# A change to a kernel

A Trainium2 kernel in raw Bass. Each change is traced through the code before it is run; then its result is given, and at the end why.

## The inputs

From the reference program:

~~~python
D_MODEL = 1024
BATCH = 1
SEQ = 256
DEPTH = 1
N_MEM = 256
EPS = 1e-6
GLA_HEADS = 4
GLA_DK = D_MODEL // 16
GLA_DV = D_MODEL // 8
GLA_RANK = 16
GLA_GATE_NORMALIZER = 16.0
GLA_CHUNK = 64
MOBA_HEADS = 4
MOBA_DH = D_MODEL // 16
MOBA_BLOCK = 256
MOBA_TOPK = 3
MOBA_QBLOCK = 128
MEM_HEADS = 4
MEM_DH = D_MODEL // 16
GLA_QK_W = GLA_HEADS * GLA_DK
GLA_V_W = GLA_HEADS * GLA_DV
MOBA_W = MOBA_HEADS * MOBA_DH
MEM_W = MEM_HEADS * MEM_DH
D_MIX = GLA_V_W + MOBA_W + MEM_W
IN_SPLITS = (GLA_QK_W, GLA_QK_W, GLA_V_W, GLA_V_W, GLA_RANK, MOBA_W, MOBA_W, MOBA_W, MEM_W)
D_IN = sum(IN_SPLITS)
N_GROUPS = 4
EXPERTS_PER_GROUP = 8
N_EXPERTS = N_GROUPS * EXPERTS_PER_GROUP
MOE_TOPK = 2
MOE_FF = D_MODEL // 2
MOE_BLOCK = 128
DEPTH_2 = 2
HEAD_DIM = 64
N_EVEN = (DEPTH_2 + 1) // 2
N_ODD = DEPTH_2 // 2
A_HEADS = D_MODEL // (4 * HEAD_DIM)
B_HEADS = D_MODEL // (2 * HEAD_DIM)
IDX_HEADS = 8
IDX_DIM = 64
TOPK_MAX = 256
C_HEADS = D_MODEL // HEAD_DIM
C_KV_HEADS = C_HEADS // 4
def setup_inputs(seed=0):
    out = dict(first_inputs(seed))
    for name, value in second_inputs(seed + 1).items():
        if name != "x":
            out[name + "_2"] = value
    return out
def setup_inputs(seed=0):
    import zlib
    import numpy as np
    out = dict(_drawn_inputs(seed))
    spreads = {}
    factors = {'mem_norm_g': 8.0,
     'gla_out_norm_g': 3.13,
     'moba_q_norm_g': 6.432,
     'moba_k_norm_g': 5.605,
     'mem_q_norm_g': 8.0,
     'mem_k_norm_g': 8.0,
     'b_router_group': 8.0,
     'b_router_expert': 3.456,
     'norm_mix_2': 3.986,
     'norm_ffn_2': 7.991,
     'qn_a_2': 8.0,
     'kn_a_2': 8.0,
     'lam_q1_2': 4.741,
     'lam_k1_2': 4.222,
     'lam_q2_2': 8.0,
     'lam_k2_2': 8.0,
     'subln_a_2': 35.774,
     'qn_b_2': 8.0,
     'kn_b_2': 8.0,
     'qn_c_2': 44.858,
     'kn_c_2': 50.283,
     'sinks_c_2': 64.0}
    for name, (base, spread) in spreads.items():
        noise = np.random.default_rng([zlib.crc32(name.encode()), seed]).standard_normal(out[name].shape)
        drawn = base * np.exp(spread * noise) if base else spread * noise
        out[name] = jnp.asarray(drawn.astype(out[name].dtype))
    for name, factor in factors.items():
        out[name] = (out[name] * factor).astype(out[name].dtype)
    return out
~~~

## The kernel

This version passes the check below. Parts that the changes do not touch are left out, as marked.

~~~python
import numpy as np
import concourse.bass as bass
from concourse import mybir
from contextlib import ExitStack
FP = mybir.dt.float32
FR = mybir.dt.float32r
I32 = mybir.dt.int32
U32 = mybir.dt.uint32
ALU = mybir.AluOpType
ACT = mybir.ActivationFunctionType
AXX = mybir.AxisListType.X
NEG = -1.0e30
EPS = 1e-6
NS = 32
NR = 5
NX = 32
MR = 2
class Chain:
    def __init__(self, e, own):
        self.e, self.own, self.n, self.last = e, own, {}, None
    def __call__(self, op, *args, up=None, **kw):
        if self.last:
            self.e.wait_ge(*self.last)
        sem = up or self.own
        op(*args, **kw).then_inc(sem, 1)
        self.n[sem.name] = self.n.get(sem.name, 0) + 1
        self.last = (sem, self.n[sem.name])
class Count:
    def __init__(self):
        self.n = {}
    def next(self, sem, by=1):
        self.n[sem.name] = self.n.get(sem.name, 0) + by
# ... lines 33 to 35 left out
class Side:
# ... lines 37 to 50 left out
    def until(self, ev, *names):
        while any(n not in ev for n in names):
            self.go(1)
class Feed:
    def __init__(self, begin, side, use=None):
        self.begin, self.side, self.use, self.fed, self.then = begin, side, use, [], {}
    def __call__(self, i):
        self.begin(i)
        self.side.go(2)
        self.fed.append(i)
        if len(self.fed) > 2:
            self.one()
    def one(self):
        i = self.fed.pop(0)
        if self.use:
            self.use(i)
        if i in self.then:
            self.then.pop(i)()
    def drain(self):
        while self.fed:
            self.one()
    def product(self, i0, n, then):
        self.then[i0 + n - 1] = then
        for i in range(i0, i0 + n):
            self(i)
def pipeline(n, *stages):
    for t in range(n + max(lag for lag, _ in stages)):
        for lag, stage in stages:
            if 0 <= t - lag < n:
# ... lines 80 to 122 stand in the diff
        for q in range(n):
            self.feed(k, q)
    def out_loads(self, j):
        self.moe["wo", j] = [self.load("w", ("wo", j, u)) for u in range(2)]
    def out_proj(self, j):
        self.first["wo", j] = len(self.chunks)
# ... lines 129 to 196 stand in the diff
    ctx = ExitStack()
    with ctx:
        part = [ctx]
        def sb(name, shape, dt=FP):
            return part[0].enter_context(nc.sbuf_tensor(name, shape, dt))
# ... lines 202 to 205 left out
        def scope():
            if part[0] is not ctx:
                part[0].close()
            part[0] = ctx.enter_context(ExitStack())
        def sem(name):
            return ctx.enter_context(nc.semaphore(name))
        ring, ringR = both("ring", [128, NR, 4096])
# ... lines 213 to 215 left out
        sc = sb("sc", [128, 1024])
        ident = sb("ident", [128, 128])
        ones = sb("ones", [128, 128])
# ... lines 219 to 227 left out
        wgk = sb("wgk", [17, 256])
        rows = sb("rows", [1, 512])
        flag = sb("flag", [1, 1], I32)
# ... lines 231 to 237 stand in the diff
        iotI = sb("iotI", [128, 32], I32)
        lrT = sb("lrT", [17, 256])
        s4 = sb("s4", [128, 8, 8])
# ... lines 241 to 249 left out
        wo = sb("wo", [128, 2, 32])
        scI = sc[:, 768:1024].bitcast(I32)
# ... lines 252 to 269 left out
        ps = [ctx.enter_context(nc.psum_tensor(f"ps{i}", [128, 512], FP)) for i in range(8)]
# ... lines 271 to 280 left out
        s_hi, s_lo, s_use, s_half = sem("s_hi"), sem("s_lo"), sem("s_use"), sem("s_half")
        s_xd = sem("s_x_added")
        s_ev = sem("s_evacuated")
        s_wlrh, s_wlr, s_gqe, s_lrp, s_lr = [sem("s_" + n) for n in ("wlr_hi", "wlr_lo", "gqk", "lr_product", "lr")]
        s_hsq, s_hred, s_hd, s_ht, s_hv = [sem("s_head_" + n) for n in ("squared", "summed", "normed", "turned", "copied")]
        s_z, s_gt, s_ge, s_gp, s_gn, s_gl = [sem("s_gate_" + n) for n in ("z", "abs", "exp", "plus", "log", "log_sigmoid")]
        s_cu, s_cum, s_ke, s_ex1, s_exq, s_ex2, s_gT = [sem("s_" + n) for n in (
            "cum_product", "cum", "kend_exp", "exp_cum", "q_decayed", "exp_minus_cum", "k_decayed")]
        s_kt, s_kend, s_ds, s_sst, s_r = [sem("s_" + n) for n in ("kend_turned", "kend", "dstate", "state", "silu_r")]
        s_at0, s_gs, s_ga, s_gvp, s_go = [sem("s_gla_" + n) for n in ("zero", "scores", "masked", "values", "out")]
# ... lines 291 to 297 stand in the diff
            "logits", "logits_copied", "logits_turned", "read", "eg", "eg_exp", "w2", "w2_exp", "M", "rank", "flag")]
        s_sel, s_gx, s_xg = [sem("s_gather_" + n) for n in ("sel", "product", "out")]
        s_mm, s_si, s_mul, s_ht_, s_hid, s_y = [sem("s_moe_" + n) for n in (
            "slot", "silu", "hid", "turned", "copied", "y")]
# ... lines 302 to 304 left out
        s_rowlam, s_lamx, s_lam2, s_lamp, s_lam = [sem("s_lam_" + n) for n in ("dots", "exp", "row", "product", "lam")]
# ... lines 306 to 309 left out
        plan = make_plan()
        nload = len(plan.loads)
        m0, m1_ = plan.experts[0], plan.experts[-1]
        order, slot, before = list(range(NR)), [], {}
        last_in = {}
        for k in range(nload):
# ... lines 316 to 319 left out
            z = order.pop(0)
            order.append(z)
            slot.append(z)
            before[k] = last_in.get(z)
            last_in[z] = k
        landed, used = [], [0] * (NR + MR)
        for k, what in enumerate(plan.loads):
            used[slot[k]] += 32 if what[0] == "gu" else 16
            landed.append((s_w[slot[k]], used[slot[k]]))
        freed = {}
# ... lines 330 to 336 stand in the diff
            return ring[:, slot[k], :] if slot[k] < NR else more[:, slot[k] - NR, :]
        first = plan.first
        nch = plan.end
        def chunk(i, a, XF):
            k, q = plan.chunks[i]
            cut = lambda z: z.rearrange("p (a b) -> p a b", a=a)
            return (cut(ring[:, slot[k], 1024 * q:1024 * q + 1024]), cut(ringR[:, slot[k], 1024 * q:1024 * q + 1024]),
# ... lines 344 to 346 left out
        def source(name):
            w_in, We, Wo = A["w_in"][0], A["w_in_even_2"][0], A["w_in_odd_2"][0]
            at = {"gqk": (w_in, 0, 512), "mqk": (w_in, 1552, 512), "mkv": (A["w_mem_kv"][0], 0, 512),
                  "mvq": (w_in, 2064, 512), "gv": (w_in, 512, 512), "gr": (w_in, 1024, 512), "ak": (We, 512, 512),
                  "aq": (We, 0, 512), "av": (We, 1024, 512), "kvi": (We, 2048, 512), "tli": (We, 2504, 256),
                  "bq": (We, 1536, 512), "kvo": (Wo, 1024, 512), "q0": (Wo, 0, 512), "q1": (Wo, 512, 512)}
            if name in at:
                w, c0, n = at[name]
# ... lines 355 to 362 left out
        def rows_of(n, ap=None):
            a = at_[0]
            at_[0] += n
            row = sc[a - first_[0]:a - first_[0] + n, 128 * len(blocks):128 * len(blocks) + 128]
# ... lines 367 to 385 left out
        cnd = rows_of(8, r128(A["c_2"][0]))[0]
        def vec64(name):
            c, row = rows_of(1)
# ... lines 389 to 418 left out
        gv, gr, mqk, mvq = [two(R1[:, 1024 * i:1024 * i + 1024], 2) for i in range(4)]
# ... lines 420 to 423 left out
        at = two(R2[:, 2560:3072], 4)
# ... lines 425 to 428 left out
        ak, aq, av, bq, kvi = [two(R1c[:, 1024 * i:1024 * i + 1024], 2) for i in (1, 0, 2, 3, 4)]
# ... lines 430 to 443 left out
        qo, kvo, kk = two(R1c[:, 0:2048], 2), two(R1c[:, 2048:3072], 2), two(R1c[:, 3072:4096], 2)
# ... lines 445 to 509 left out
        def sync(sp):
            def load(k):
                what = plan.loads[k]
                if before[k] is not None:
                    sp.wait_ge(*freed[before[k]])
                elif slot[k] >= NR:
                    sp.wait_ge(s_hn0, 3)
                dst = place(k)
                if what[0] == "gu":
                    _, l, u = what
                    w = dst.rearrange("p (m c n) -> p m c n", m=2, c=8)
                    for m, name in enumerate(("ffn_gate_2", "ffn_up_2")):
                        sp.dma_start(w[:, m], nat(A[name][l], 0, 8, 256 * u, 256 * u + 256)).then_inc(s_w[slot[k]], 16)
                    return
                if what[0] == "ada":
                    _, l, i = what
                    src = nat(A["ada_w_2"][l], 0, 8, 512 * i, 512 * i + 512)
                elif what[0] == "moe":
                    _, name, g, q = what
                    w = A[name][0, 4 * g:4 * g + 4]
                    if name == "w_down":
                        src, dst = w[:, 128 * q:128 * q + 128, :].rearrange("e p n -> p e n"), dst.rearrange("p (e n) -> p e n", e=4)
                    else:
                        src = w.rearrange("e (p c) n -> p e c n", c=8)[:, :, 2 * q:2 * q + 2, :]
                        dst = dst.rearrange("p (e c n) -> p e c n", e=4, c=2)
                    sp.dma_start(dst, src).then_inc(s_w[slot[k]], 16)
                    return
                else:
                    src = source(what[1])
                dst = dst[:, 0:src.shape[1] * src.shape[2]].rearrange("p (a b) -> p a b", a=src.shape[1])
                sp.dma_start(dst, src).then_inc(s_w[slot[k]], 16)
            for row, ap in rows_first:
                sp.dma_start(row, ap).then_inc(s_rows0, 16)
# ... lines 543 to 573 left out
        def gpsimd(pool):
            G = Chain(pool, s_pool)
            side = Side()
            steps = lambda n: iter(range(n))
            G(pool.memset, ident[:, :], 0.0)
            G(pool.affine_select, out=ident[:, :], in_=ident[:, :], compare_op=ALU.not_equal, fill=1.0, base=0,
              pattern=[[-1, 128]], channel_multiplier=1)
            G(pool.memset, ones[:, :], 1.0, up=s_ident)
            G(pool.affine_select, out=gmask[:, :], in_=ones[:, :], compare_op=ALU.is_ge, fill=0.0, base=0,
              pattern=[[1, 128]], channel_multiplier=-1)
            G(pool.memset, gmask[0:64, 64:128], 0.0)
            G(pool.affine_select, out=strict[:, :], in_=ones[:, :], compare_op=ALU.is_ge, fill=0.0, base=-1,
              pattern=[[1, 128]], channel_multiplier=-1)
            G(pool.iota, scI, pattern=[[1, 256]], base=-128, channel_multiplier=-1, up=s_masks)
            pool.wait_ge(s_negcopy, 1)
            G(pool.affine_select, out=negd[:, :], in_=negd[:, :], compare_op=ALU.is_ge, fill=NEG, base=128,
              pattern=[[-1, 256]], channel_multiplier=1)
# ... lines 591 to 622 stand in the diff
                yield
            def indexer(a):
# ... lines 625 to 627 left out
                G(pool.affine_select, out=sco[:, 0:w], in_=sco[:, 0:w], compare_op=ALU.is_ge, fill=-3.0e38, base=128 * a,
# ... lines 629 to 631 left out
            def then_bq():
                yield from steps(4)
                ev.add("bT")
# ... lines 635 to 641 stand in the diff
            feed.drain()
            side.until(ev, "qk")
            attend(2, 2)
            side.add(steps(5))
# ... lines 646 to 669 stand in the diff
            C = Count()
            side, ev = Side(), set()
            steps = lambda n: iter(range(n))
            act_op = act.activation
            two4 = lambda z: z.rearrange("p (j n) -> p j n", j=4)
# ... lines 675 to 694 stand in the diff
                if i >= 3:
                    act.wait_ge(s_use, i - 2)
                copy(wh, w, up=s_hi)
                ada(("f", i))
            def evacuate(dst, bs, i):
                act.wait_ge(s_use, i + 1)
                for a in range(2):
                    copy(dst[:, a, :], ps[bs[a]][:, 0:dst.shape[2]], up=s_ev)
# ... lines 703 to 706 left out
            def norm(dst, src, ss, ready, junk=None):
                S(act_op, st[:, 250:251], ones[:, 0:1], ACT.Sqrt)
# ... lines 709 to 731 left out
            def attend(n, beside):
                at_n = attns[n]
                def scores(u):
                    side.go(beside)
                    if n == 3 and u == 4:
                        side.until(ev, "sel1")
                    ada(("u", n, u))
                def weights(u):
                    U, unit = at_n.u0 + u, at_n.units[u]
                    z, w = s4[:, U % 8, :], unit.nk + (unit.sink is not None)
                    for m in range(2):
                        pm = at_n.pb[:, U % 4, 257 * m:257 * m + w]
                        act.wait_ge(s_mx, 2 * U + m + 1)
                        S(act_op, pm, pm, ACT.Exp, bias=z[:, m:m + 1], scale=-1.0, accum_out=z[:, 2 + m:3 + m], up=s_ex)
                def copies(u):
                    U, w = at_n.u0 + u, 128 * at_n.units[u].blocks
                    act.wait_ge(s_tr, U + 1)
                    if U >= 2:
                        act.wait_ge(s_pv, all_values[U - 2])
                    copy(at_n.pT[:, U % 2, 0:w], ps[4 + U % 2][:, 0:w], up=s_cp)
                def fins(u):
                    unit = at_n.units[u]
                    if unit.last and unit.lam is None:
                        act.wait_ge(s_pv, at_n.pv[u])
                        copy(hH[:, unit.dst, unit.out], ps[6][:, unit.out], up=s_oh)
                pipeline(len(at_n.units), (4, copies), (5, fins), (1, weights), (0, scores))
# ... lines 758 to 766 left out
            def modulated(l, which, tb, *ready):
                norm(hn, x, st[:, 24:26], ready)
                for c in range(8):
                    tmp = RRc[:, 256 * (c % 4):256 * (c % 4) + 256]
                    if c % 2:
# ... lines 772 to 774 left out
                        S(act_op, tmp, ps[4 + c % 4][:, 0:256], ACT.Identity, bias=modc[:, l, which, c:c + 1],
                          scale=st[:, 96 + c:97 + c])
# ... lines 777 to 934 left out
            def ffn(l, tb, adds):
                def fin(u):
                    act.wait_ge(s_use, first["gu", l] + 4 * u + 4)
                    if l or u:
                        act.wait_ge(s_hf, 11 * l + u)
                    for i in range(2):
                        S(act_op, sc[:, 256 * i:256 * i + 256], ps[2 * ((u + 1) % 3) + i][:, 0:256], ACT.Silu, up=s_fs)
                    yield
                    act.wait_ge(s_fm, 2 * (11 * l + u) + 2)
                    copy(hfH[:, 2 * u:2 * u + 2, :], sc[:, 0:512].rearrange("p (k n) -> p k n", k=2), up=s_fh)
                    yield
                    ev.update({("hid", l, 2 * u), ("hid", l, 2 * u + 1)})
                def next_fin(u):
                    side.end()
                    side.add(fin(u))
                def use(i):
                    if i >= first["dn", l]:
                        side.until(ev, ("hid", l, i - first["dn", l]))
                feed = Feed(lambda i: begin(i, XFc), side, use)
                for u in range(11):
                    feed.then[first["gu", l] + 4 * u + 3] = lambda u=u: next_fin(u)
                for i in range(first["gu", l], first["dn", l] + 22):
# ... lines 957 to 964 stand in the diff
            def work_kvo():
                yield from headnorm(heads(kvo[:, :, 0:256]), 4)
# ... lines 967 to 970 left out
            feed = Feed(lambda i: begin(i, XFc), side)
            feed.then[first["kvo"] + 3] = ends("kvo", kvo, [0, 1], work_kvo())
            for i in range(4):
                if i == 2:
                    ada(("n", 1, 0))
                    modulated(1, 0, 48, [(s_xd, 10)], [(s_xd, 12)])
                feed(first["kvo"] + i)
            feed.product(first["q0"], 4, ends("q0", qo[:, :, 0:512], [2, 3], work_q(0)))
            feed.product(first["q1"], 4, ends("q1", qo[:, :, 512:1024], [4, 5], work_q(1)))
            feed.drain()
            side.until(ev, "qk0")
            attend(4, 1)
            ada(("o", 2))
            out_proj(2, 56, XFc, t4.end)
            ffn(1, 56, 16)
        @block.vector
        def vector(dve):
            V = Chain(dve, s_dve)
            C = Count()
            side, ev = Side(), set()
# ... lines 991 to 1002 stand in the diff
                          adac[l][j][:, 4 * u:4 * u + 4], ALU.add, up=s_modc)
            def begin(i, XF):
# ... lines 1005 to 1007 left out
                ada(("f", i))
            def root(var, n, up=None):
# ... lines 1010 to 1014 left out
                V(stt, out=q, in0=y, scalar=-0.5, in1=y, op0=ALU.mult, op1=ALU.mult)
                V(tt, q, q, var, ALU.mult)
                V(stt, out=var, in0=q, scalar=1.5, in1=y, op0=ALU.add, op1=ALU.mult, up=up)
# ... lines 1018 to 1057 left out
            def attend(n, beside):
                at_n = attns[n]
                def scores(u):
                    side.go(beside)
                    if n == 3 and u == 4:
                        side.until(ev, "sel1")
                    ada(("u", n, u))
                def weights(u):
                    U, unit = at_n.u0 + u, at_n.units[u]
                    z, nk, k = s4[:, U % 8, :], unit.nk, U % 4
                    if U >= 4:
                        dve.wait_ge(s_tr, U - 3)
                    if unit.sink is not None:
                        V(dve.tensor_copy, two(at_n.pb[:, k, :], 2)[:, :, nk:nk + 1], unit.sink.unsqueeze(2))
                    dve.wait_ge(s_sc, 2 * U + 2)
                    for m in range(2):
                        V(dve.tensor_tensor_reduce, at_n.pb[:, k, 257 * m:257 * m + nk], ps[2 * (U % 2) + m][:, 0:nk], unit.bias,
                          -unit.slopes[m], 3.0e38 if unit.sink is None else unit.sink[:, m:m + 1], ALU.add, ALU.min,
                          z[:, m:m + 1], up=s_mx)
                def norms(u):
                    U, unit = at_n.u0 + u, at_n.units[u]
                    z, p = s4[:, U % 8, :], two(at_n.pb[:, U % 4, :], 2)[:, :, 0:unit.nk]
                    dve.wait_ge(s_ex, 2 * U + 2)
                    V(dve.reciprocal, z[:, 4:6], z[:, 2:4])
                    if unit.lam is None:
                        V(tt, p, p, z[:, 4:6].unsqueeze(2).to_broadcast([128, 2, unit.nk]), ALU.mult, up=s_nm)
                    else:
                        V(tt, z[:, 5:6], z[:, 5:6], unit.lam, ALU.mult)
                        V(ts, p[:, 1], p[:, 1], z[:, 5:6], None, ALU.mult)
                        V(stt, out=p[:, 0], in0=p[:, 0], scalar=z[:, 4:5], in1=p[:, 1], op0=ALU.mult, op1=ALU.subtract, up=s_nm)
                def fins(u):
                    unit = at_n.units[u]
                    if unit.lam is not None:
                        dve.wait_ge(s_pv, at_n.pv[u])
                        V(dve.tensor_copy, mix[:, unit.a, 128 * unit.dst:128 * unit.dst + 128], ps[6][:, 0:128], up=s_fin)
                    elif unit.last:
# ... lines 1094 to 1100 stand in the diff
                    for c in range(4):
                        dve.wait_ge(*C.next(s_tH))
                        V(stt, out=hL[:, c, :], in0=ps[4 + c][:, 0:256], scalar=gc, in1=hH[:, c, :].bitcast(FP), op0=ALU.mult,
                          op1=ALU.subtract, up=s_tL)
                for c in range(8):
                    begin(first["wo", j] + c, XF)
            def add_x(gate, n, end):
                for a in range(2):
# ... lines 1109 to 1112 left out
                    if gate is not None and C.n.get("s_ada_gate"):
                        dve.wait_ge(*C.now(s_gate))
                    for d in range(2):
                        xs = x[:, a, 512 * d:512 * d + 512]
                        if gate is None:
# ... lines 1118 to 1172 left out
            def work_v():
# ... lines 1174 to 1176 left out
                for hp in range(2):
                    yield
                    for n in range(3):
# ... lines 1180 to 1183 left out
                        else:
                            V(stt, out=sst[:, hp, n, :], in0=sst[:, hp, n - 1, :], scalar=dec[:, 4 * hp + n:4 * hp + n + 1],
                              in1=p, op0=ALU.mult, op1=ALU.add, up=s_sst)
            feed = Feed(lambda i: begin(i, XF), side)
# ... lines 1188 to 1195 left out
            for a, b, g in ((0, 2, g_mbq), (2, 6, g_qa), (6, 10, g_qb), (10, 18, g_qc)):
                V(ts, qcol[:, a:b], qcol[:, a:b], g, None, ALU.mult)
# ... lines 1198 to 1204 stand in the diff
            feed.product(first["gr"], 4, lambda: None)
            feed.drain()
# ... lines 1207 to 1209 left out
            headturn(mqT, 2, g_meq, [4], scale=0.125)
            headturn(mkT, 2, g_mek, [6])
            def gla_scores(u):
# ... lines 1213 to 1217 left out
                V(dve.copy_predicated, at[:, u % 4, :], gmask[:, :].bitcast(U32), ps[u % 4][:, 0:128], up=s_ga)
            pipeline(8, (0, gla_scores))
            def head_norm128():
                q = sc[:, 0:512].rearrange("p (h d) -> p h d", d=128)
# ... lines 1222 to 1296 left out
            V(ts, wo[:, :, :], r_, float(NS), None, ALU.is_ge)
            V(tt, wo[:, :, :], wo[:, :, :], wt[:, :, :], ALU.mult)
            V(dve.tensor_reduce, st[:, 88:89], ps[6][:, 64:96], AXX, ALU.max)
            V(dve.tensor_copy, flag[0:1, 0:1], st[0:1, 88:89], up=s_flag)
            def select(g):
                for a in range(2):
                    br = rk[:, a, 4 * g:4 * g + 4].unsqueeze(2).to_broadcast([128, 4, 32])
                    V(tt, sel[:, g % 2, a], br, bi[:, 0:4, :], ALU.is_equal, up=s_sel)
            def gathered(g):
                for h in range(2):
                    dve.wait_ge(s_gx, 2 * g + h + 1)
                    V(tt, xg[:, g % 2, 4 * h:4 * h + 4, :], ps[6 + h][:, :].rearrange("p (c n) -> p c n", c=4),
                      g_ffn[:, 4 * h:4 * h + 4].unsqueeze(2).to_broadcast([128, 4, 128]), ALU.mult, up=s_xg)
            def scattered(g):
                for a in range(2):
                    for d in range(2):
                        xs = x[:, a, 512 * d:512 * d + 512]
                        dve.wait_ge(s_sx, 4 * g + 2 * a + d + 1)
# ... lines 1315 to 1321 stand in the diff
                bw = wt[:, a, :].unsqueeze(2).to_broadcast([128, 32, 32])
                br = rk[:, a, :].unsqueeze(2).to_broadcast([128, 32, 32])
                V(tt, slots_w, br, bi, ALU.is_equal)
# ... lines 1325 to 1377 left out
            def work_tli():
                dve.wait_ge(s_ev, 20)
# ... lines 1380 to 1441 left out
            def ffn(l, tb, n):
                def fin(u):
                    yield
                    tmp = two(sc[:, 0:512], 2)
                    for i in range(2):
                        dve.wait_ge(s_fs, 2 * (11 * l + u) + i + 1)
                        V(tt, tmp[:, i], tmp[:, i], ps[2 * ((u + 1) % 3) + i][:, 256:512], ALU.mult, up=s_fm)
                    yield
                    dve.wait_ge(s_fh, 11 * l + u + 1)
                    V(tt, hfL[:, 2 * u:2 * u + 2, :], tmp, hfH[:, 2 * u:2 * u + 2, :].bitcast(FP), ALU.subtract, up=s_hf)
                    ev.update({("hid", l, 2 * u), ("hid", l, 2 * u + 1)})
                def next_fin(u):
                    side.end()
                    side.add(fin(u))
                def use(i):
                    if i >= first["dn", l]:
                        side.until(ev, ("hid", l, i - first["dn", l]))
                feed = Feed(lambda i: begin(i, XFc), side, use)
                for u in range(11):
                    feed.then[first["gu", l] + 4 * u + 3] = lambda u=u: next_fin(u)
                for i in range(first["gu", l], first["dn", l] + 22):
                    if i == first["gu", l] + 2:
# ... lines 1464 to 1471 stand in the diff
            def work_kvo():
                yield from headnorm(heads(kvo[:, :, 0:256]), 4, st[:, 128:144], 1.0)
                for a in range(2):
                    for i in range(2):
                        o = kk[:, a, :].rearrange("p (h i d) -> p h i d", h=4, i=2)[:, :, i, :]
                        V(dve.tensor_copy, o, kvo[:, a, 0:256].rearrange("p (h d) -> p h d", d=64),
# ... lines 1478 to 1484 left out
            feed = Feed(lambda i: begin(i, XFc), side)
            feed.then[first["kvo"] + 3] = ends(work_kvo())
            for i in range(4):
                if i == 2:
                    add_x(gates[:, 0, 1, :], 3, first["kvo"])
# ... lines 1490 to 1496 left out
            attend(4, 1)
            ada(("o", 2))
            out_proj(2, None, hL_at, XFc)
            ffn(1, 56, 4)
            add_x(gates[:, 1, 1, :], 5, first["dn", 1] + 22)
        @block.tensor
        def tensor(pe):
# ... lines 1504 to 1506 left out
            free = {}
            def take(*banks):
                for b in banks:
                    if b in free:
                        pe.wait_ge(*free.pop(b))
            def mm(out, lhsT, rhs, start, stop):
                return pe.matmul(out, lhsT, rhs, start=start, stop=stop, skip_group_check=True)
            def tr(out, in_):
# ... lines 1515 to 1531 stand in the diff
                    else:
                        for n in range(4):
                            t = mm(ps[7][:, n:n + 1], acc[:, 128 * n:128 * n + 128], ones[:, 0:1], True, True)
                        t.then_inc(s_ac, 1)
                        free[7] = C.next(s_modc)
            def turn_rows(b):
                a, n = blocks[b]
                take(7)
                tr(ps[7][:, 0:n], sc[0:n, 128 * b:128 * b + 128]).then_inc(s_ct, 1)
                free[7] = (s_cols, b + 1)
            def turn(src, bs, lay=None):
                for c in range(8):
                    b = bs[c % len(bs)]
                    take(b)
# ... lines 1546 to 1548 left out
                    free[b] = C.next((s_rt1 if c % 2 else s_rt0) if lay else s_tL)
# ... lines 1550 to 1618 left out
            def attend(n, beside, ready):
                at_n = attns[n]
                def scores(u):
# ... lines 1622 to 1627 left out
                    for m in range(2):
                        b = 2 * (U % 2) + m
                        take(b)
                        mm(ps[b][:, 0:unit.nk], unit.q[m], unit.k[m], True, True).then_inc(s_sc, 1)
# ... lines 1632 to 1709 left out
            def work_v():
# ... lines 1711 to 1717 left out
                for hp in range(2):
                    yield
                    for n in range(3):
# ... lines 1721 to 1723 left out
                        pe.wait_ge(s_ev, 8)
# ... lines 1725 to 1805 left out
            mm(ps[6][:, 64:96], ones[:, :], M[:, 1, :], False, True).then_inc(s_rank, 1)
# ... lines 1807 to 1816 left out
            def up(g, m):
# ... lines 1818 to 1820 left out
                for q in range(4):
                    n = 12 * g + 4 * m + q
                    w = place(plan.experts[n]).rearrange("p (e c n) -> p e c n", e=4, c=2)
                    pe.wait_ge(*landed[plan.experts[n]])
# ... lines 1825 to 1839 left out
            def down(g):
# ... lines 1841 to 1850 left out
                for j in range(4):
                    n = 12 * g + 8 + j
                    w = place(plan.experts[n]).rearrange("p (e n) -> p e n", e=4)
                    pe.wait_ge(*landed[plan.experts[n]])
# ... lines 1855 to 1913 left out
            take(7)
            pe.wait_ge(s_lam2, 1)
            mm(ps[7][:, 0:1], ones[0:1, :], rows[0:1, 452:453], True, True)
            mm(ps[7][:, 1:17], ones[0:1, :], rows[0:1, 40:56], True, True).then_inc(s_lamp, 1)
            free[7] = (s_lam, 1)
            def work_ak():
                yield from steps(4)
            def work_aq():
                pe.wait_ge(s_hd, 4)
                headturn(ak, 4, [6, 7])
                yield from steps(5)
            def work_av():
                pe.wait_ge(s_hd, 5)
                headturn(aq, 4, [6, 7])
                ev.add("qk")
                yield
            def work_tli():
                yield
                headturn(kvi[:, :, 128:512], 3, [7])
                yield
                pe.wait_ge(s_ik, 1)
                headturn(tli[:, :, 56:184], 1, [7])
                headturn(ikd, 1, [7])
                yield
            def indexer(a):
                w = 128 * (a + 1)
                for hp in range(4):
                    take(7)
                    pe.wait_ge(s_hv, 12)
                    for i in range(2):
                        if i:
                            pe.wait_ge(s_ix, 8 * a + 2 * hp + 1)
                        mm(ps[7][:, w * i:w * i + w], iqT[64 * i:64 * i + 64, hp, 128 * a:128 * a + 128],
                           ikT[64 * i:64 * i + 64, 0, 0:w], True, True).then_inc(s_ix, 1)
                    free[7] = C.next(s_rl)
# ... lines 1949 to 1978 left out
            def ffn(l, tb, n):
# ... lines 1980 to 1985 left out
                def used(i):
# ... lines 1987 to 1999 left out
                    if q == 0:
                        take(*bs)
# ... lines 2002 to 2004 left out
                    for a in range(2):
                        for c in range(4):
                            for p, (x_, z) in enumerate(((hH, wh), (hL_ff, wh), (hH, wl))):
                                t = mm(ps[bs[a]][:, 256 * m:256 * m + 256], z[:, c, 128 * a:128 * a + 128],
                                       x_[:, 4 * ch + c, :], ch == 0 and c == 0 and p == 0, ch == 1 and c == 3 and p == 2)
                    t.then_inc(s_use, 1)
                    if q == 3:
                        for b in bs:
                            free[b] = C.next(s_fm)
                feed = Feed(begin, side, used)
                for u in range(11):
                    feed.then[first["gu", l] + 4 * u + 3] = lambda u=u: next_fin(u)
                for i in range(first["gu", l], first["dn", l] + 22):
# ... lines 2018 to 2025 stand in the diff
            def work_kvo():
                yield from steps(4)
# ... lines 2028 to 2034 left out
            feed = Feed(begin, side, use)
            for q in range(4):
                how[first["kvo"] + q] = ([0, 1], 512, q, q == 3, hH, hL_at, XFc, 40)
            feed.then[first["kvo"] + 3] = ends(work_kvo())
            for i in range(4):
                if i == 2:
                    ada(("n", 1, 0))
                    turn_hn(6)
                feed(first["kvo"] + i)
# ... lines 2044 to 2074 left out
~~~

## The check

Each version is built for the chip and then run in the instruction-level simulator with its race detector on. The run must end, and the outputs must be finite and agree with the reference within bounds. A version can fail by a data race, a semaphore race, a deadlock, NaN or inf, wrong values, a read of memory that it has not written, or a refusal by the build. The simulator fills memory that was never written with NaN and refuses most reads of bytes that still belong to an earlier tile. The race detector takes semaphore waits and drains, with what follows from them, as order. Queue order serves between TensorE's matmuls and transposes, except in the row-tile case below; on another engine it does not order a compute instruction's write after an earlier compute instruction's read, whatever the distance. It also counts as data races, when nothing orders them, two engines on one PSUM bank and 32-partition quadrant, reads included; two matmuls from different row tiles of one tiling mode into one bank and quadrant; and two Pool instructions in which different Q7 cores both read or both write the same 16 partitions, the cores being counted from each operand's start partition. A wait on an engine's compute instruction covers its earlier compute instructions. Most reads of SBUF or PSUM bytes last written under another tensor's name are refused, padding included.

## Change 1, to the kernel above

~~~diff
--- before.py
+++ after.py
@@ -80,43 +80,24 @@
                 stage(t - lag)
 class Plan:
     def __init__(self):
-        self.loads, self.ada_order, self.rows, self.closes = [], [], {}, {}
+        self.loads, self.ada_order, self.rows = [], [], {}
         self.chunks, self.first = [], {}
-        self.wdone = []
-        self.todo = [(l, i) for l in range(2) for i in range(12)]
-        self.at, self.unit, self.pending = 8, -1, []
-        self.rate = 0
+        self.pending = None
         self.moe, self.experts = {}, []
     def load(self, kind, *what):
         self.loads.append((kind, *what))
         return len(self.loads) - 1
     def feed(self, load, q):
-        i = len(self.chunks)
         self.chunks.append((load, q))
-        for _ in range(self.rate):
-            self.step(("f", i))
-    def step(self, point):
-        if self.at == 8:
-            if not self.todo:
-                return
-            l, i = self.todo.pop(0)
-            self.unit += 1
-            self.ada_order.append((l, i, self.load("ada", l, i)))
-            self.at = 0
-        self.rows.setdefault(point, []).append((self.unit, self.at))
-        if self.at == 7:
-            self.pending.append(self.unit)
-        self.at += 1
-        if self.at == 3:
-            self.close(point)
     def close(self, point):
-        if self.pending:
-            v = self.pending.pop(0)
-            self.rows.setdefault(point, []).append((v, "close"))
-    def until(self, left, point):
-        while len(self.todo) > left or self.at < 8:
-            self.step(point)
+        if self.pending is not None:
+            self.rows.setdefault(point, []).append((self.pending, "close"))
+            self.pending = None
+    def ada(self, point):
         self.close(point)
+        v = self.pending = len(self.ada_order)
+        self.ada_order.append((v // 12, v % 12, self.load("ada", v // 12, v % 12)))
+        self.rows.setdefault(point, []).append((v, "run"))
     def product(self, name, n, part=None):
         k = self.load("w", name)
         self.first[name] = len(self.chunks)
@@ -129,68 +110,64 @@
         for k in self.moe["wo", j]:
             for q in range(4):
                 self.feed(k, q)
-    def units(self, blk, n, rows, wo_at=None, j=None):
+    def units(self, blk, n, runs, wo_at=None, j=None):
         for u in range(n):
-            for _ in range(rows):
-                self.step(("u", blk, u))
+            if u in runs:
+                self.ada(("u", blk, u))
             if u == wo_at:
                 self.out_loads(j)
-    def ffn(self, l, left):
+    def ffn(self, l, first_runs, runs):
         self.first["gu", l] = len(self.chunks)
         for u in range(11):
             k = self.load("gu", l, u)
             for q in range(4):
-                self.rate = 1 if u or q > 1 else 0
                 if u == 0 and q == 2:
-                    self.until(left, ("n", l, 2))
+                    for _ in range(first_runs):
+                        self.ada(("n", l, 2))
+                    self.close(("n", l, 2))
                 self.feed(k, q)
         self.first["dn", l] = len(self.chunks)
         for u in range(6):
-            if u == 5:
-                self.rate = 0
-                self.until(12 - 12 * l, ("d", l))
             k = self.load("w", ("dn", l, u))
             for q in range(min(4, 22 - 4 * u)):
+                if 4 * u + q in runs:
+                    self.ada(("f", len(self.chunks)))
                 self.feed(k, q)
-        self.rate = 0
 def make_plan():
     p = Plan()
     for name in ("gqk", "mqk", "mkv"):
         p.product(name, 4)
-    p.rate = 1
     for name in ("mvq", "gv", "gr"):
         p.product(name, 4)
-    p.rate = 0
-    p.units(1, 8, 2, 2, 0)
-    p.until(20, ("o", 0))
+    p.units(1, 8, (0, 2, 4, 6), 2, 0)
+    p.close(("o", 0))
     p.out_proj(0)
     for g in range(NX // 4):
         for name in ("w_gate", "w_up", "w_down"):
             for q in range(4):
                 p.experts.append(p.load("moe", name, g, q))
-    p.rate = 1
     for name in ("ak", "aq", "av", "kvi"):
         p.product(name, 4)
     p.product("tli", 2)
     p.product("bq", 4)
-    p.rate = 0
-    p.units(2, 8, 1)
-    p.units(3, 8, 2, 0, 1)
+    p.units(2, 8, (0, 2, 4, 6))
+    p.units(3, 8, (0, 2, 4, 6), 2, 1)
     p.out_proj(1)
-    p.ffn(0, 14)
+    p.ffn(0, 2, (4, 10))
     k = p.load("w", "kvo")
     p.first["kvo"] = len(p.chunks)
     p.feed(k, 0)
     p.feed(k, 1)
-    p.until(8, ("n", 1, 0))
+    p.ada(("n", 1, 0))
+    p.ada(("n", 1, 0))
     p.feed(k, 2)
     p.feed(k, 3)
     p.product("q0", 4)
     p.product("q1", 4)
-    p.units(4, 16, 2, 6, 2)
-    p.until(6, ("o", 2))
+    p.units(4, 16, (2, 4, 6, 8, 10, 12), 8, 2)
+    p.close(("o", 2))
     p.out_proj(2)
-    p.ffn(1, 2)
+    p.ffn(1, 0, ())
     p.end = len(p.chunks)
     return p
 def build(nc, A, out_ap, dbg):
@@ -231,7 +208,8 @@
         modc = sb("modc", [128, 2, 4, 8])
         gates = sb("gates", [128, 2, 2, 1024])
         cs = sb("cs", [128, 8])
-        accs = [sc[:, 512:1024], sb("acc", [128, 512])[:, :]]
+        acc = sb("acc", [128, 512])
+        csr = sb("csr", [128, 8, 32])
         qcol = sb("qcol", [128, 18])
         zero = sb("zero", [128, 1])
         iot = sb("iot", [128, 32])
@@ -291,7 +269,7 @@
         s_gla = sem("s_gla")
         s_sc, s_mx, s_ex, s_nm, s_tr, s_cp, s_pv, s_oh, s_fin = [sem("s_attn_" + n) for n in (
             "scores", "max", "exp", "normed", "turned", "copied", "values", "out_hi", "out")]
-        s_csx, s_cs, s_arow, s_aadd, s_ac, s_gate, s_modc = [sem("s_ada_" + n) for n in ("cs_exp", "cs", "row", "add", "closed", "gate", "col")]
+        s_csx, s_cs, s_ar, s_acp, s_ac, s_gate, s_modc = [sem("s_ada_" + n) for n in ("cs_exp", "cs", "run", "copied", "closed", "gate", "col")]
         s_gc = sem("s_gc")
         s_rt0, s_rt1 = sem("s_router_turned_dve"), sem("s_router_turned_act")
         s_lgp, s_lgT, s_lgt, s_lg, s_eg, s_egx, s_w2, s_w2x, s_M, s_rank, s_flag = [sem("s_router_" + n) for n in (
@@ -330,7 +308,7 @@
         for i, (k, q) in enumerate(plan.chunks):
             freed[k] = (s_use, i + 1)
         for v, (_, _, k) in enumerate(plan.ada_order):
-            freed[k] = (s_aadd, 7 * v + 7)
+            freed[k] = (s_ar, v + 1)
         for m, k in enumerate(plan.experts):
             freed[k] = (s_mm, m + 1)
         def place(k):
@@ -591,32 +569,17 @@
             G(pool.affine_select, out=negw[:, :], in_=negd[:, :], compare_op=ALU.is_ge, fill=NEG, base=-1,
               pattern=[[1, 256]], channel_multiplier=-1)
             G(pool.iota, iotI[:, :], pattern=[[1, 32]], base=0, channel_multiplier=0, up=s_iota)
-            def ada(point):
-                for v, c in plan.rows.get(point, ()):
-                    if c == "close" or c == 0:
-                        continue
-                    k = plan.ada_order[v][2]
-                    pool.wait_ge(s_arow, 8 * v + c + 1)
-                    G(pool.tensor_tensor, accs[v % 2], accs[v % 2], ring[:, slot[k], 512 * c:512 * c + 512], ALU.add,
-                      up=s_aadd)
             def attend(n, beside):
                 for u in range(len(attns[n].units)):
                     side.go(beside)
                     if n == 3 and u == 4:
                         side.until(ev, "sel1")
-                    ada(("u", n, u))
             G(pool.memset, zero[:, :], 0.0)
             for c, values in enumerate(slope_cols):
                 for r, value in zip(rows2, values):
                     G(pool.memset, qcol[r, c:c + 1], float(value), up=s_slopes)
-            for i in range(first["gr"] + 4):
-                ada(("f", i))
             pool.wait_ge(s_gT, 1)
             G(pool.memset, at, 0.0, up=s_at0)
-            attend(1, 1)
-            ada(("o", 0))
-            for i in range(first["wo", 0], first["ak"]):
-                ada(("f", i))
             ev = set()
             def then_av():
                 ev.add("qk")
@@ -635,7 +598,7 @@
                 yield
                 yield from indexer(0)
                 yield from indexer(1)
-            feed = Feed(lambda i: ada(("f", i)), side)
+            feed = Feed(lambda i: None, side)
             for name, n, work in (("ak", 4, steps(4)), ("aq", 4, steps(5)), ("av", 4, then_av()), ("kvi", 4, steps(3)),
                                   ("tli", 2, steps(3)), ("bq", 4, then_bq())):
                 feed.product(first[name], n, lambda work=work: side.add(work))
@@ -646,24 +609,6 @@
             side.until(ev, "sel0", "bT")
             attend(3, 2)
             side.end()
-            for i in range(first["wo", 1], first["gu", 0]):
-                ada(("f", i))
-            for l in range(2):
-                for i in range(first["gu", l], first["dn", l] + 22):
-                    if i == first["gu", l] + 2:
-                        ada(("n", l, 2))
-                    if i == first["dn", l] + 20:
-                        ada(("d", l))
-                    ada(("f", i))
-                if l == 0:
-                    for i in range(first["kvo"], first["q1"] + 4):
-                        ada(("f", i))
-                        if i == first["kvo"] + 1:
-                            ada(("n", 1, 0))
-                    attend(4, 1)
-                    ada(("o", 2))
-                    for i in range(first["wo", 2], first["wo", 2] + 8):
-                        ada(("f", i))
         @block.scalar
         def scalar(act):
             S = Chain(act, s_act)
@@ -675,20 +620,14 @@
             def copy(out, in_, scale=1.0, up=None):
                 S(act_op, out, in_, ACT.Copy, scale=scale, up=up)
             def ada(point):
-                for v, c in plan.rows.get(point, ()):
+                for v, what in plan.rows.get(point, ()):
                     l, i, k = plan.ada_order[v]
-                    if c == "close":
-                        if i // 2 in (2, 5):
-                            act.wait_ge(s_ac, v + 1)
-                            copy(gates[:, l, i // 6, 512 * (i % 2):512 * (i % 2) + 512], ps[7][:, :], up=s_gate)
-                        continue
-                    w = ring[:, slot[k], 512 * c:512 * c + 512]
-                    if c == 0:
-                        act.wait_ge(*landed[k])
-                        act.wait_ge(s_cs, 1)
-                        if v >= 2:
-                            act.wait_ge(s_ac, v - 1)
-                    copy(w if c else accs[v % 2], w, scale=cs[:, c:c + 1], up=s_arow)
+                    if what == "run":
+                        act.wait_ge(s_ar, v + 1)
+                        copy(acc[:, :], ps[7][:, :], up=s_acp)
+                    elif i // 2 in (2, 5):
+                        act.wait_ge(s_ac, v + 1)
+                        copy(gates[:, l, i // 6, 512 * (i % 2):512 * (i % 2) + 512], ps[7][:, :], up=s_gate)
             def begin(i, XF):
                 w, wl, wh = chunk(i, 1, XF)
                 act.wait_ge(*landed[plan.chunks[i][0]])
@@ -957,8 +896,6 @@
                     if i == first["gu", l] + 2:
                         ada(("n", l, 2))
                         modulated(l, 2, tb, [(s_xd, adds - 2)], [(s_xd, adds)])
-                    if i == first["dn", l] + 20:
-                        ada(("d", l))
                     feed(i)
                 feed.drain()
             ffn(0, 40, 8)
@@ -991,12 +928,12 @@
             steps = lambda n: iter(range(n))
             tt, ts, stt = dve.tensor_tensor, dve.tensor_scalar, dve.scalar_tensor_tensor
             def ada(point):
-                for v, c in plan.rows.get(point, ()):
+                for v, what in plan.rows.get(point, ()):
                     l, i, k = plan.ada_order[v]
                     j, u = i // 2, i % 2
-                    if c == "close" and j in (2, 5):
+                    if what == "close" and j in (2, 5):
                         C.next(s_gate)
-                    elif c == "close":
+                    elif what == "close":
                         dve.wait_ge(s_ac, v + 1)
                         dve.wait_ge(*all_small)
                         V(tt, modc[:, l, {0: 0, 1: 1, 3: 2, 4: 3}[j], 4 * u:4 * u + 4], ps[7][:, 0:4],
@@ -1094,7 +1031,7 @@
                         dve.wait_ge(s_oh, at_n.oh[u])
                         V(tt, at_n.hL[:, unit.dst, unit.out], ps[6][:, unit.out], hH[:, unit.dst, unit.out].bitcast(FP), ALU.subtract,
                           up=s_fin)
-                pipeline(len(at_n.units), (5, fins), (1, weights), (2, norms), (0, scores))
+                pipeline(len(at_n.units), (1, weights), (2, norms), (5, fins), (0, scores))
             def out_proj(j, gain, hL, XF):
                 if gain:
                     V(ts, gc, gain[0], gain[1], None, ALU.mult, up=s_gc)
@@ -1198,7 +1135,8 @@
             dve.wait_ge(s_csx, 1)
             V(ts, cs[:, :], cs[:, :], 1.0, None, ALU.add)
             V(dve.reciprocal, cs[:, :], cs[:, :])
-            V(tt, cs[:, :], cs[:, :], cnd, ALU.mult, up=s_cs)
+            V(stt, out=cs[:, :], in0=cs[:, :], scalar=1.0 / 32.0, in1=cnd, op0=ALU.mult, op1=ALU.mult)
+            V(dve.tensor_copy, csr[:, :, :], cs[:, :].unsqueeze(2).to_broadcast([128, 8, 32]), up=s_cs)
             feed.product(first["mkv"], 4, ends(headnorm(heads(mkv[:, :, 0:256]), 4, st[:, 128:144], 1.0)))
             feed.product(first["mvq"], 4, ends(work_vq()))
             feed.product(first["gv"], 4, ends(work_v()))
@@ -1315,7 +1253,6 @@
                         V(tt, xs, xs, ps[5 if d else 2][:, :], ALU.add, up=s_xs)
             select(0)
             gathered(0)
-            dve.wait_ge(s_ac, 3)
             for a in range(2):
                 if a:
                     dve.wait_ge(s_tg, 2)
@@ -1464,8 +1401,6 @@
                         add_x(gates[:, l, 0, :], n, first["gu", l])
                         ada(("n", l, 2))
                         modulated(l, 2, g_ffn2[l], hL_ff, tb)
-                    if i == first["dn", l] + 20:
-                        ada(("d", l))
                     feed(i)
                 feed.drain()
             ffn(0, 40, 2)
@@ -1515,17 +1450,24 @@
                 n = in_.shape[0]
                 return pe.transpose(out, in_, ident[0:n, 0:n])
             def ada(point):
-                for v, c in plan.rows.get(point, ()):
-                    if c != "close":
+                for v, what in plan.rows.get(point, ()):
+                    l, i, k = plan.ada_order[v]
+                    take(7)
+                    if what == "run":
+                        w = ring[:, slot[k], :].rearrange("p (c n) -> p c n", c=8)
+                        pe.wait_ge(*landed[k])
+                        if v == 0:
+                            pe.wait_ge(s_cs, 1)
+                        for c in range(8):
+                            t = mm(ps[7][32 * (c % 4):32 * (c % 4) + 32, :], csr[:, c, :], w[:, c, :], c < 4, c >= 4)
+                        t.then_inc(s_ar, 1)
+                        free[7] = (s_acp, v + 1)
                         continue
-                    l, i, k = plan.ada_order[v]
-                    acc = accs[v % 2]
-                    take(7)
-                    pe.wait_ge(s_aadd, 7 * v + 7)
+                    pe.wait_ge(s_acp, v + 1)
                     if i // 2 in (2, 5):
                         if v == 4:
                             pe.wait_ge(*all_small)
-                        mm(ps[7][:, :], ones[:, :], acc, True, False)
+                        mm(ps[7][:, :], ones[:, :], acc[:, :], True, False)
                         mm(ps[7][:, :], ones[0:1, :], gates[0:1, l, i // 6, 512 * (i % 2):512 * (i % 2) + 512], False,
                            True).then_inc(s_ac, 1)
                         free[7] = C.next(s_gate)
@@ -2018,8 +1960,6 @@
                     if i == first["gu", l] + 2:
                         ada(("n", l, 2))
                         turn_hn(n)
-                    if i == first["dn", l] + 20:
-                        ada(("d", l))
                     feed(i)
                 feed.drain()
             ffn(0, 32, 5)
~~~

### Trace

1. Hunks in order.
- `Plan`: per-row `step` replaced by `ada(point)`, which closes the pending unit, issues one "ada" load and appends a "run".
- `units`, `ffn`, `make_plan`: new run points; `("d", l)` points and rates go.
- SBUF: `accs` replaced by `acc` [128,512]; new `csr` [128,8,32].
- Semaphores `s_arow`, `s_aadd` become `s_ar`, `s_acp`; `freed[k] = (s_ar, v + 1)`.
- Pool: `ada`, `attend(1,1)`, `attend(4,1)` and the ada loops removed.
- ACT `ada`: "run" copies `ps[7]` to `acc`; "close" copies gates.
- DVE `ada`: rename. DVE `attend` order becomes weights, norms, fins, scores.
- DVE: `cs` scaled by 1/32, broadcast to `csr`, `s_cs`.
- DVE: `wait_ge(s_ac, 3)` removed.
- PE `ada`: eight matmuls into `ps[7]` quadrants, `s_ar`, `free[7]`.

2. Unit count and points. Attention 1: v=0..3; `("o",0)` closes 3. Attention 2: v=4..7. Attention 3: v=8..11. `("n",0,2)`: close 11, run 12, close 12, run 13, close 13. Chunks `dn`+4 and `dn`+10: v=14, 15. `("n",1,0)`: close 15, run 16, close 16, run 17. Attention 4: close 17 at u=2, runs 18..23; `("o",2)` closes 23. Total 24.
Deadlines: `gates[0,0]` (v=4,5) closes by attention 2, u=4. `modc[0]` columns from v=6..9 and `gates[0,1]` (v=10,11) close by `("n",0,2)`. `modulated(1,0)` needs v=12..15; 15 closes in `ada(("n",1,0))` just before it. v=16,17 close before `add_x(gates[1,0])`. `modulated(0,0)` needs v=0..3, closed before the experts. Every value is ready in program order.

3. PE run, PSUM bits. c=0..3 write partitions 0, 32, 64, 96 of `ps[7]` with `start=True`; c=4..7 write the same quadrants with `start=False`. The Trainium skill, "PSUM — Partial Sum Buffer", states that `first_mm` clears bits only for the bank × quadrants written, and that groups in different quadrants of a bank are independent. So quadrant q holds chunk q plus chunk q+4. K=128 throughout, so these are column tiles of one row tile; output starts 32j match the column tile. N=512 fp32 is one bank. All 128×512 elements are written before the ACT copy.

4. Values. `csr[p,c,j] = silu(c)[p,c]/32`. Each of 32 partitions of quadrant q holds S_q/32, where S_q sums chunks q and q+4 over p. The close sums `acc` over 128 partitions with `ones`: 32·ΣS_q/32 = the full dot product. The layout `p (c n)`, c=8, n=512 equals the old `512*c` slice. 1/32 is exact. `cnd` in the `stt` is the operand of the old `tt`; both inputs have 128 partitions from 0.

5. `ps[7]` and `acc` ordering. Run v: `take(7)` meets the previous reader, then `s_ar` on the last matmul. ACT waits `s_ar>=v+1`, copies, raises `s_acp`. Close v waits `take(7)` = `(s_acp, v+1)` and writes `ps[7]`, then sets `free[7]` to `s_modc` or `s_gate`. ACT's write of `acc` for v+1 follows `s_ar>=v+2`, raised by a PE instruction later than close v's reads of `acc`; a wait on an engine's compute instruction covers its earlier compute instructions. `csr` is read after `s_cs` at v=0, and PE order covers the later units. The ring slot is freed on `s_ar`, from the last reader. Does another bank 7 user between run v and close v harm anything? It takes `(s_acp, v+1)`, the result already sits in `acc`, and close takes whatever `free[7]` that user left. The `C.next(s_modc)` and `C.next(s_gate)` order is the close order on all engines.

6. Ring order for deadlock. Each ada load is appended at its point, in consumption order. With NR=5 a load outside the experts waits for the load five earlier. Attention 1: loads ada0, ada1, wo, wo, ada2, ada3. ada0 reuses the slot of `mqk`; ada1 `mkv`; wo `mvq`, `gv`; ada2 `gr`; ada3 reuses ada0's. All are freed before need. Attention 2: ada4..7. Attention 3: ada8, ada9, wo, wo, ada10, ada11: ada11 waits for ada8, ada10 for ada7. Then `gu`0 waits for ada9; ada12 and ada13 wait for the two `wo` loads, i.e. `s_use` of the `out_proj` chunks. At `("n",0,2)` `add_x(..., first["gu"])` has those used, and `Feed` lags two chunks, so after feeding gu+0 and gu+1 nothing earlier is pending. `("f", dn+4)`: ada14 follows dn0 and reuses the slot five back, among gu7..gu8, long used. `("n",1,0)`: sequence dn3, dn4, dn5, kvo, ada16, ada17. ada16 waits for dn2 and ada17 for dn3 when ada15 sits before dn3 (appended after dn2's load): order dn2, ada15, dn3, dn4, dn5, kvo, ada16, ada17 gives ada16←ada15 and ada17←dn3, both done after `feed.drain()`. Attention 4: ada18..21, wo, wo, ada22, ada23: ada22←ada19 region, ada23←ada20; freed. Lines 316–319 are left out.

7. Cross-engine order in the attention step. DVE at step t: weights(t-1), norms(t-2), fins(t-5), then scores with `ada`. ACT: copies, fins, weights(t-1), scores. ACT weights(t-1) waits `s_mx` from DVE weights(t-1), first in DVE's step. DVE close v at scores(u) waits `s_ac`, which needs `s_acp` from ACT two steps earlier. ACT run at scores(u) waits `s_ar`; PE's run waits `s_modc` from DVE scores(u), which follows DVE fins(u-5) waiting `s_pv` and `s_oh`. ACT fins come before ACT scores in the step. PE's stage order is left out; if values(u-5) is issued at an earlier step or earlier in this one, no cycle forms. DVE's `ada` stays last in its step as before, with the same three stages ahead of it, so the reorder adds no dependency to it. Does fins after weights close a cycle? DVE weights(t-1) waits `s_tr>=U-3` and `s_sc` of step t-1; both come from PE work of earlier steps. The reorder touches `pb`, `s4`, `ps[6]` with unchanged waits.

8. Removed `dve.wait_ge(s_ac, 3)`. It guarded `sc[:,512:1024]`, formerly `accs[0]`. `sc` no longer holds an accumulator, and DVE already waits `s_ac>=4` at `("o",0)`. No access loses its order.

9. Removed Pool blocks. Their waits on other engines were on `s_arow` only. `side` is empty during `attend(1,1)`, and `side.end()` precedes the later removals. Pool's remaining `memset at` keeps `wait_ge(s_gT,1)`. Did the `s_arow` waits order Pool's indexer `affine_select` on `sco`? Its own waits stand in lines 625–627, left out. Pool's `side.go` counts are unchanged.

10. Bank 7 timing. Runs now occupy `ps[7]` during attention 2 beside PE `indexer` and `headturn(...,[7])`, all through `take(7)`. PE side work at scores(u) waits ACT's `s_acp` from an earlier step; the side step counts per engine are the same, and `side.go` precedes `ada` in both printed versions. In `ffn`, run 14 occurs in `begin` during the down chunks; the banks used there are left out, as are most of the MoE uses of banks 6 and 7, which follow close 3. Run 3's `free[7]` is popped by close 3. In attention 1, DVE's side work and `free[7]` are left out.

11. Space. `acc` existed already; `csr` adds 8·32·4 = 1024 bytes a partition. The total cannot be formed.

12. Forecast. No printed line shows a fault. The riskiest new access is the quadrant-wise write of `ps[7]` and its copy to `acc`, closed by `take(7)`, `act.wait_ge(s_ar, v + 1)` and `free[7] = (s_acp, v + 1)`. Remaining doubt lies in unprinted PE stage order and bank 7 users. The version should pass.

Verdict before the run: it passes the check (chance of passing: 66 in 100).

### Result

The version failed with a data race.

~~~text
RaceCondition: Single-core race (core 0)
READ(R_c) without proper synchronization with prior op WRITE(R_c) which is Activation instruction #240, but this READ is only synchronized with Activation instructions through #239.
Prior Instruction I-2018 : ACT Activation wait:S[s_hi]>=50 out=[dt.float32@R_c_set+4096:[[13312, 128], [1, 512]]] in=[dt.float32@ps0_set:[[512, 128], [1, 512]], 0, 1, 0] func=ActivationFunctionType.Copy  update:S[s_evacuated]++1
Current Instruction I-12478 :  PE Matmult wait:S[s_head_copied]>=8 out=[dt.float32@ps7_set:[[512, 128], [1, 128]]] in=[dt.float32@ident_set:[[128, 128], [1, 128]], dt.float32@R_c_set+4224:[[13312, 128], [1, 128]]] start_tensor_calc=True stop_tensor_calc=True is_transpose=True tile_size=(128, 128) tile_position=(0, 0) 
~~~

## Trying a fix

ACT #240 copies `ps0` into `R_c` at 4096 and raises `s_evacuated`: that is `kvi[:, 0, :]`. The PE transpose at 4224 is the first block of `headturn(kvi[:, :, 128:512], 3, [7])` in `work_tli`; its `s_head_copied>=8` only frees bank 7. The old plan closed v=5 at `("f", 50)`, so `free[7] = C.next(s_gate)` made the next user of bank 7 wait for an ACT copy issued after #240. The new points in `units` move that close into attention 2, and the incidental cover goes. PE needs an evacuation wait before this headturn, where the unordered reads start. DVE's `work_tli` already waits for `s_ev` 20; the left-out evacuations likely make that the count through `tli`, hence `kvi` too. The next `tli` headturns already have `s_ik`.

~~~diff
--- before.py
+++ after.py
@@ -1872,4 +1872,5 @@
             def work_tli():
                 yield
+                pe.wait_ge(s_ev, 20)
                 headturn(kvi[:, :, 128:512], 3, [7])
                 yield
~~~

The wait covers both halves of `kvi` and the raw `av` values. Its ACT copies need chunks through 49, which PE has issued by then, and the next PE step waits for `s_ik`, which DVE raises after the same count, so a new deadlock is unlikely. No space is added. The main risk is another ordering that the old `s_aadd` or `s_gate` waits supplied, in left-out lines of later phases, hidden so far by this race. Chance of passing: 66 in 100.

The patched version passed the check.

The run confirms that a wait on `s_ev` before the `kvi` headturn closes the race and that the check finds no second fault behind it; the patched version was not run on a chip. The patch cures the fault but likely over-orders: count 20 likely takes in `tli`'s evacuation, which the `kvi` headturn does not read. That count, and `s_ik` being raised after it, were guesses at left-out lines.

## Why change 1 failed

The check's rule decides: only a wait that covers ACT's write, on that write or on a later ACT instruction, directly or through another engine, orders PE's read. Before the change, close 5's gate copy supplied it through bank 7, likely in `headturn`'s left-out take. The Trainium skill, "Trainium Architecture — The Big Picture", calls unsynchronised access between engines a real hazard, so a chip could transpose stale `kvi`.

The trace in hindsight. No step asked what order was lost in the stretch `ak` to `bq`, from which the `make_plan` hunk removed `p.rate = 1` and with it closes 4 and 5. Step 10 says bank 7 users go "all through `take(7)`", which treats `take(7)` only as a guard of the bank. Step 9 lists the lost waits of Pool alone. It was assumed that moving the closes removed no order for other buffers.

The printed code showed the gap: `work_aq` and `work_av` wait on `s_hd` before `headturn`, while `work_tli` has a bare `yield`.

Step 6 has two slips. ada14 follows the `dn`1 load, not `dn`0, and by the step's own count of five reuses the slot of `gu`8. "ada16 waits for dn2" is false; the later ada15 is right. Step 12's "No printed line shows a fault" is false, and the access it calls riskiest, the write of `ps[7]` and its copy to `acc`, is not the one that raced. The trace named no fault at all.

To carry over. When a change moves or deletes work interleaved with other products, list the cross-engine waits that each engine loses at the old points, including those left in `free[...]`. Then check every access from those points on, reads and writes alike, whose order after another engine's access rested on one of those waits: some other chain of waits must still supply it.
